# A change to a kernel

A Trainium2 kernel in raw Bass. Each change is traced through the code before it is run; then its result is given, and at the end why.

## The inputs

From the reference program:

~~~python
D_MODEL = 1024
BATCH = 1
SEQ = 2048
DEPTH = 2
DEC_BATCH = 8
DEC_SEQ = 8
PAST_LEN = 2048
PAGE_SIZE = 128
HEAD_DIM = 64
MIX_DIM = D_MODEL
M_HEADS = MIX_DIM // (4 * HEAD_DIM)
R_HEADS = MIX_DIM // (4 * HEAD_DIM)
A_HEADS = MIX_DIM // (2 * HEAD_DIM)
A_KV_HEADS = A_HEADS // 4
M_DIM = M_HEADS * HEAD_DIM
R_DIM = R_HEADS * HEAD_DIM
A_DIM = A_HEADS * HEAD_DIM
A_KV_DIM = A_KV_HEADS * HEAD_DIM
WINDOW = 128
CHUNK = 128
N_BUCKETS = 32
REL_MAX_DIST = 128
ROPE_BASE = 10000.0
NORM_EPS = 1e-6
IN_SPLITS = (M_DIM, M_DIM, M_DIM, M_DIM, M_DIM, M_HEADS, M_HEADS,
             R_DIM, R_DIM, R_DIM, R_DIM,
             A_DIM, A_KV_DIM, A_KV_DIM, A_DIM)
IN_COLS = 5 * M_DIM + 2 * M_HEADS + 4 * R_DIM + 2 * A_DIM + 2 * A_KV_DIM
kernel_name = "hybrid_mlstm_retention_swa_step"
_drawn_inputs = setup_inputs
def setup_inputs(seed: int = 0) -> dict:
    key = jax.random.key(seed)
    ks = jax.random.split(key, 18)
    nrm = jax.random.normal
    f32 = jnp.float32
    gate_base = jnp.stack([jnp.zeros((M_HEADS,), f32), jnp.linspace(3.0, 6.0, M_HEADS, dtype=f32)])
    return {
        "x_prompt": nrm(ks[0], (BATCH, SEQ, D_MODEL), f32),
        "x_sample": nrm(ks[1], (DEC_BATCH, DEC_SEQ, D_MODEL), f32),
        "state_mlstm_C": 0.5 * nrm(ks[2], (DEPTH, DEC_BATCH, M_HEADS, HEAD_DIM, HEAD_DIM), f32),
        "state_mlstm_n": 0.5 * nrm(ks[3], (DEPTH, DEC_BATCH, M_HEADS, HEAD_DIM), f32),
        "state_mlstm_m": 0.5 * nrm(ks[4], (DEPTH, DEC_BATCH, M_HEADS), f32),
        "state_ret_S": 0.5 * nrm(ks[5], (DEPTH, DEC_BATCH, R_HEADS, HEAD_DIM, HEAD_DIM), f32),
        "cache_win_k": nrm(ks[6], (DEPTH, DEC_BATCH, WINDOW, A_KV_HEADS, HEAD_DIM), f32),
        "cache_win_v": nrm(ks[7], (DEPTH, DEC_BATCH, WINDOW, A_KV_HEADS, HEAD_DIM), f32),
        "norm_gain": 1.0 + 0.01 * nrm(ks[8], (DEPTH, D_MODEL), f32),
        "w_in": nrm(ks[9], (DEPTH, D_MODEL, IN_COLS), f32) * D_MODEL ** -0.5,
        "mlstm_gate_bias": gate_base[None] + 0.1 * nrm(ks[10], (DEPTH, 2, M_HEADS), f32),
        "mlstm_norm_gain": 1.0 + 0.01 * nrm(ks[11], (DEPTH, M_DIM), f32),
        "ret_norm_gain": 1.0 + 0.01 * nrm(ks[12], (DEPTH, R_DIM), f32),
        "attn_sinks": 0.5 * nrm(ks[13], (DEPTH, A_HEADS), f32),
        "rel_bias_table": 0.5 * nrm(ks[14], (N_BUCKETS, A_HEADS), f32),
        "w_out": nrm(ks[15], (DEPTH, MIX_DIM, D_MODEL), f32) * MIX_DIM ** -0.5,
        "final_norm_gain": 1.0 + 0.01 * nrm(ks[16], (D_MODEL,), f32),
    }
def setup_inputs(seed=0):
    import zlib
    import numpy as np
    out = dict(_drawn_inputs(seed))
    spreads = {}
    factors = {'norm_gain': 2.835,
     'mlstm_norm_gain': 8.0,
     'ret_norm_gain': 23.487,
     'attn_sinks': 29.943,
     'final_norm_gain': 32.587}
    for name, (base, spread) in spreads.items():
        noise = np.random.default_rng([zlib.crc32(name.encode()), seed]).standard_normal(out[name].shape)
        drawn = base * np.exp(spread * noise) if base else spread * noise
        out[name] = __import__('jax').numpy.asarray(drawn.astype(out[name].dtype))
    for name, factor in factors.items():
        out[name] = (out[name] * factor).astype(out[name].dtype)
    return out
~~~

## The kernel

This version passes the check below. Parts that the changes do not touch are left out, as marked.

~~~python
from contextlib import ExitStack
import numpy as np
import concourse.bass as bass
from concourse import mybir
F32, F16, I32 = mybir.dt.float32, mybir.dt.float16, mybir.dt.int32
ALU = mybir.AluOpType
ACT = mybir.ActivationFunctionType
AX = mybir.AxisListType
D_MODEL, SEQ, DEPTH = 1024, 2048, 2
DEC_BATCH, DEC_SEQ, PAST_LEN = 8, 8, 2048
HD, P = 64, 128
M_HEADS = R_HEADS = 4
A_HEADS, A_KV = 8, 2
WINDOW = CHUNK = 128
# ... lines 15 to 21 left out
MASKED = -1e30
# ... lines 23 to 26 left out
AQ, AK, AV, AZ = 2312, 2824, 2952, 3080
IN_COLS = 3592
BLOCK = {"gates": (MZ, RQ), "mqk": (MQ, MV), "mvo": (MV, MZ), "rqk": (RQ, RV), "rvz": (RV, AQ),
         "akv": (AK, AZ), "aq": (AQ, AK), "az": (AZ, IN_COLS)}
ORDER = ["gates", "mqk", "mvo", "rqk", "rvz", "akv", "aq", "az"]
SAMPLE_ORDER = ["gates", "rqk", "rvz", "akv", "aq", "az", "mqk", "mvo"]
NBLK = len(ORDER)
EARLY = 3
# ... lines 35 to 40 stand in the diff
    at, out = 0, {}
    for name, width in parts:
        out[name] = (at, at + width)
        at += width
# ... lines 45 to 51 stand in the diff
    return 2 * (h % 2) + h // 2
SLOTS = [slot(h) for h in range(4)]
def shape_constants():
    f = np.float32
    c = np.zeros((P, N128), f)
    def put(name, a):
        lo, hi = C128[name]
        a = np.asarray(a, f).reshape(len(a), -1)
        c[:len(a), lo:hi] = a
    log_g = np.log1p(-np.exp2(f(-5.0) - np.arange(R_HEADS, dtype=f))).astype(f)
    def retention(length, chunk, suffix):
        i = np.arange(length)
# ... lines 64 to 66 left out
        d = np.where(ok[:, None, :], np.exp(log_g[None, :, None] * np.maximum(diff, 0)[:, None, :]), 0)
        put("dmat" + suffix, (d.astype(f) * f(QK_SCALE))[:, SLOTS])
        put("mask" + suffix, np.where(ok, 0.0, MASKED))
        pos = (i % chunk).astype(f)
        put("inter" + suffix, np.exp(log_g[None] * (pos[:, None] + f(1))))
        put("tail" + suffix, np.exp(log_g[None] * (f(chunk - 1) - pos[:, None])).astype(f) * f(QK_SCALE))
        full = np.exp(log_g * f(chunk)).astype(f)
        put("full" + suffix, [[full[2 * p + j // HD] for p in range(PAIRS)] for j in range(P)])
    retention(CHUNK, CHUNK, "")
# ... lines 76 to 81 stand in the diff
    put("own", np.arange(TS)[:, None] // DEC_SEQ == np.arange(DEC_BATCH)[None])
    r = np.zeros((4, N4), f)
    def row(name, a):
        lo, hi = C4[name]
        r[:, lo:hi] = a
    h = np.arange(4)[:, None]
    row("parity", h % 2 == np.arange(P)[None] // HD)
    row("pair", h // 2 == np.arange(2)[None])
    row("slot", np.arange(4)[None] == np.array(SLOTS)[:, None])
    row("ones", 1)
    first = (np.arange(TS) % DEC_SEQ == 0)[None]
    row("keep", 1 - first)
    row("drop", np.where(first, MASKED, 0))
    row("row_head", h == (np.arange(P)[None] % 32) // DEC_SEQ)
    dist = 255 - np.arange(TOEP)
    d = np.maximum(dist, 1).astype(f)
    exact = N_BUCKETS // 2
    large = exact + (np.log(d / exact) / np.log(REL_MAX_DIST / exact) * (N_BUCKETS - exact)).astype(np.int32)
    bucket = np.where(dist < exact, dist, np.minimum(large, N_BUCKETS - 1))
    seen = (dist >= 0) & (dist < WINDOW)
    onehot = np.zeros((N_BUCKETS + 1, TOEP), f)
# ... lines 103 to 105 left out
    inv = (f(ROPE_BASE) ** (-np.arange(half, dtype=f) / f(half))).astype(f)
    pos = np.concatenate([np.arange(SEQ), PAST_LEN + np.arange(TS) % DEC_SEQ]).astype(f)
    ang = (pos[:, None] * inv[None]).astype(f)
    cos, sin = np.cos(ang).astype(f), np.sin(ang).astype(f)
    rope = np.concatenate([cos, cos, -sin, sin], axis=1)
    return {"c128": c, "c4": r, "onehot": onehot, "rope": rope}
def build(nc, A, O):
    ctx = ExitStack()
    with ctx:
        part = [""]
        def sb(name, shape, scope=ctx, dtype=F32):
            return scope.enter_context(nc.sbuf_tensor(name + part[0], shape, dtype))
# ... lines 118 to 125 left out
        class Chain:
            def __init__(self, name, steps):
                self.sem, self.steps, self.k = sem(name), steps, 0
            def begin(self, eng, rnd):
                self.eng, self.base, self.k = eng, rnd * self.steps, 0
            def step(self, ins):
# ... lines 132 to 134 left out
            def end(self):
                assert self.k == self.steps, (self.sem, self.k)
# ... lines 137 to 151 left out
        bias = sb("bias", [P, A_HEADS, 2 * WINDOW])
# ... lines 153 to 159 left out
        def const(name, rows=P):
            lo, hi = C128[name]
            return k128[0:rows, lo:hi]
        def const4(name):
            lo, hi = C4[name]
            return k4[:, lo:hi]
        ident = const("ident")
        T01 = ctx.enter_context(nc.psum_tensor("T01", [P, 1024], F32))
        J01 = ctx.enter_context(nc.psum_tensor("J01", [P, 1024], F32))
        W03 = ctx.enter_context(nc.psum_tensor("W03", [P, 2048], F32))
        T = [T01[:, 0:512], T01[:, 512:1024]]
# ... lines 171 to 181 left out
        def load_w(eng, layer, b):
            lo, hi = BLOCK[b]
# ... lines 184 to 265 left out
        def seen(event, layer):
            o = order_of[event]
            return o.sem, layer * len(o.events) + o.events.index(event) + 1
# ... lines 269 to 272 left out
        C = {n: sem("c_" + n) for n in ["max_ready", "max_stored", "max_loaded", "scale_ready", "t", "hi", "lo_dve",
# ... lines 274 to 285 left out
        def sample_part_in(layer, scope):
# ... lines 287 to 304 left out
            qkM = sb("qkM_s", [P, 4, TS], scope)
# ... lines 306 to 320 left out
            big = sq[:].rearrange("p (b e) -> p b e", b=DEC_BATCH)
            pTn = sq[0:DEC_SEQ, :].rearrange("p (t r) -> p t r", t=4)
            ge_all = sb("ge_s", [P, 1280], scope)
            ge = ge_all[0:TS, :]
# ... lines 325 to 352 left out
            with nc.Block() as block:
# ... lines 354 to 409 left out
                def _(pool):
                    for j, b in enumerate(SAMPLE_ORDER):
                        w = BLOCK[b][1] - BLOCK[b][0]
                        for k in range(1, KT, 2):
                            i = KT * (NBLK * layer + j) + k
                            pool.wait_ge(C["hi"], i + 1)
                            nc.gpsimd.tensor_tensor(pair[b][:, k, 1, :], wt[:, i % TRING, 0:w], pair[b][:, k, 0, :],
                                                    ALU.subtract).then_inc(C["lo_pool"], 1)
                    pool.wait_ge(s_evac, NBLK * L1)
                    pool.wait_ge(*seen("keys_psum", layer))
                    own = bc(const("own", TS), HD)
# ... lines 421 to 430 left out
                def _(pe):
# ... lines 432 to 450 left out
                    nc.tensor.transpose(T[0][0:4, TS:2 * TS], PS[:, MF:MF + 4], idt).then_inc(raised("gate_psum"), 1)
# ... lines 452 to 462 left out
                    last_mm.then_inc(raised("mqk_psum"), 1)
# ... lines 464 to 537 left out
                    last_mm.then_inc(raised("r_out_psum"), 1)
# ... lines 539 to 569 left out
                def _(act):
# ... lines 571 to 582 left out
                    nc.scalar.activation(xy, xl, ACT.Exp, scale=-0.5).then_inc(raised("x_rstd"), 1)
# ... lines 584 to 586 left out
                    def evac(i):
                        b = SAMPLE_ORDER[i]
                        act.wait_ge(s_proj, NBLK * layer + i + 1)
                        lo, hi = BLOCK[b]
                        src = J[i % 2][0:TS, 0:hi - lo]
                        scale = out_scale[0:TS, IDX[b]:IDX[b] + 1]
                        def cp(dst, src):
                            return nc.scalar.activation(dst, src, ACT.Copy, scale=scale)
                        if b == "mvo":
                            cp(vaug[:, :, 0:HD], heads(src[:, 0:256]))
                            cp(PS[:, MO:MZ], src[:, 256:512]).then_inc(s_evac, 1)
# ... lines 598 to 600 left out
                        else:
                            cp(PS[:, lo:hi], src).then_inc(s_evac, 1)
                    def scaled(n):
# ... lines 604 to 611 left out
                        nc.scalar.activation(wt[:, i % TRING, 0:region[b].shape[2]], region[b][:, k, :], ACT.Copy,
                                             scale=gs[:, j, k:k + 1]).then_inc(C["t"], 1)
                    scaled(0)
                    for n in range(NBLK * KT):
# ... lines 616 to 620 left out
                        nc.scalar.copy(pair[b][:, k, 0, :], wt[:, i % TRING, 0:region[b].shape[2]]).then_inc(C["hi"], 1)
# ... lines 622 to 624 left out
                    nc.scalar.activation(ge[:, 768:1280], PS[:, AZ:IN_COLS], ACT.Exp, scale=-1.0).then_inc(raised("gexp_z"), 1)
# ... lines 626 to 628 left out
                    nc.scalar.activation(ge[:, 0:256], PS[:, MO:MZ], ACT.Exp, scale=-1.0).then_inc(raised("gexp_o"), 1)
# ... lines 630 to 634 left out
                    nc.scalar.activation(rln, rex, ACT.Ln, bias=1.0).then_inc(raised("rows_ln"), 1)
                    act.wait_ge(*seen("aqk_psum", layer))
                    act.wait_ge(s_evac, NBLK * L1)
                    act.wait_ge(*seen("mqk_psum", layer))
                    nc.scalar.copy(qkM[:].rearrange("p k t -> p (k t)"), B[3][:, 0:256]).then_inc(raised("mqk"), 1)
# ... lines 640 to 642 left out
                    nc.scalar.activation(rE4, rE4, ACT.Exp).then_inc(raised("rows_exp"), 1)
# ... lines 644 to 654 left out
                    nc.scalar.copy(qkR[:].rearrange("p k t -> p (k t)"), T[1][:, 0:256]).then_inc(raised("rqk"), 1)
                    act.wait_ge(*seen("nback_psum", layer))
                    nc.scalar.copy(nb8[:], T[0][0:DEC_BATCH, 0:256]).then_inc(raised("nback"), 1)
                    act.wait_ge(*seen("h_var", layer))
                    act_s.step(nc.scalar.activation(hl, hvar, ACT.Ln))
                    nc.scalar.activation(hy, hl, ACT.Exp, scale=-0.5).then_inc(raised("h_rstd"), 1)
                    act_s.end()
                @block.vector
                def _(dve):
# ... lines 664 to 708 left out
                    for j in range(NBLK):
                        b = SAMPLE_ORDER[j]
                        for k in range(0, KT, 2):
# ... lines 712 to 714 left out
                            dve.wait_ge(C["hi"], i + 1)
                            V.tensor_tensor(pair[b][:, k, 1, :], wt[:, i % TRING, 0:region[b].shape[2]],
                                            pair[b][:, k, 0, :], ALU.subtract).then_inc(C["lo_dve"], 1)
# ... lines 718 to 779 left out
                    V.tensor_tensor(EM, heads(T[1][0:TS, 0:256]), const("mask_s", TS).unsqueeze(1)
                                    .to_broadcast([TS, 4, TS]), ALU.add).then_inc(raised("masked"), 1)
# ... lines 782 to 801 left out
                        st(V.tensor_tensor(nint, B[2 + h % 2][0:TS, 256 + 8 * (h // 2):264 + 8 * (h // 2)], const("own", TS), ALU.mult))
                        st(V.tensor_reduce(nu[:, h, HD:HD + 1], nint, AX.X, ALU.add))
                    nc.vector.memset(dn, 0.0).then_inc(raised("kw"), 1)
                    own = bc(const("own", TS), HD)
# ... lines 806 to 832 left out
                    st(V.tensor_tensor(heads(HH[:, 256:512]), heads(HH[:, 256:512]), bc(const("inter_s", TS), HD), ALU.mult))
                    dve.wait_ge(*seen("r_out_psum", layer))
                    st(V.tensor_tensor(HH[:, 256:512], HH[:, 256:512], B[3][0:TS, 0:256], ALU.add))
                    for p in range(PAIRS):
                        last_op = V.scalar_tensor_tensor(Sst[:, p], Sst[:, p], const("full_s")[:, p:p + 1],
                                                         J[p].rearrange("p (b e) -> p b e", b=DEC_BATCH), ALU.mult, ALU.add)
                    last_op.then_inc(raised("state_r"), 1)
                    st(V.tensor_tensor(HH[:, 0:256], HH[:, 0:256], ge[:, 0:256], ALU.mult))
# ... lines 841 to 848 left out
                    V.tensor_copy(pT[:].rearrange("p t r -> p (t r)"), T[1])
                    V.tensor_copy(pTn.rearrange("p t r -> p (t r)"), T[0][0:DEC_SEQ, :]).then_inc(raised("pT"), 1)
                    dve.wait_ge(*seen("probs", layer))
                    st(V.tensor_tensor(rden, rs, es, ALU.add))
                    st(V.reciprocal(rden, rden))
# ... lines 854 to 858 left out
                    V.tensor_tensor(mix[:, 0:512], HH[:], ge[:, 256:768], ALU.mult)
                    dve.wait_ge(*seen("oT_psum", layer))
                    st(V.tensor_tensor(mix[:, 512:1024], B[0][0:TS, :], ge[:, 768:1280], ALU.mult))
# ... lines 862 to 872 left out
        names = ["x_loaded", "rope_loaded", "mixmr_stored", "mixa_stored", "x_var", "x_rstd", "u_ready",
                 "uT_psum", "uT_hi", "uT_ready",
                 "aqk_psum", "qA_ready", "kA_ready", "kprev_ready", "vprev_ready",
                 "scores_psum", "scores_read", "max_ready", "probs_ready", "pT_psum", "pTa_ready", "pTb_ready",
                 "o_psum", "o_read", "mixa_ready", "proj_done", "proj_evac",
# ... lines 878 to 884 stand in the diff
        c_head = Chain("dve_head", 10)
# ... lines 886 to 905 left out
        def prompt_part_in(layer, scope):
            uT = sb("uT", [P, 2, KT, CHUNK], scope, F16)
            PB = sb("PB", [P, IN_COLS], scope)
# ... lines 909 to 914 left out
            qkM = sb("qkM", [P, 4, P], scope)
            qkR = sb("qkR", [P, 4, P], scope)
            EM = sb("EM", [P, 4, P], scope)[:]
            WR = sb("WR", [P, 4, P], scope)[:]
# ... lines 919 to 924 stand in the diff
            mixa = sb("mixa", [P, 512], scope)
# ... lines 926 to 945 left out
            def bc(a, n):
                return a.unsqueeze(2).to_broadcast([a.shape[0], a.shape[1], n])
# ... lines 948 to 950 left out
                return W03[:, 512:1536].rearrange("p (o r) -> p o r", o=2)[:, :, 0:2 * width]
# ... lines 952 to 957 stand in the diff
            N0 = layer * CHUNKS
            def over_chunks(eng, unit, then=lambda: None):
                unit(N0, 0, None, True, True)
                unit(N0 + 1, 1, "first", True, True)
                with eng.Fori(2, CHUNKS - 1) as c:
                    unit(N0 + c, c, "full", True, True)
                unit(N0 + CHUNKS - 1, CHUNKS - 1, "full", True, False)
                then()
                unit(N0 + CHUNKS, CHUNKS, "full", False, False)
            with nc.Block() as block:
                @block.sync
                def _(sp):
                    NE = N0 + CHUNKS
                    def store_states():
                        sp.wait_ge(E["m_out_read"], NE)
                        sp.wait_ge(E["r_out_read"], NE)
# ... lines 974 to 983 left out
                        for name, col in (("win_k_p", AK), ("win_v_p", AV)):
                            sp.dma_start(O[name][layer, 0].rearrange("w k d -> w (k d)"), PB[:, col:col + P]
                                         ).then_inc(prompt_stored, 16)
                    def unit(n, c, attn, project, more):
# ... lines 988 to 992 left out
                        if attn:
# ... lines 994 to 1000 left out
                        if not project:
# ... lines 1002 to 1016 left out
                def _(pe):
# ... lines 1018 to 1034 left out
                    def unit(n, c, attn, project, more):
                        if attn:
                            pe.wait_ge(E["proj_evac"], NBLK * n)
                            pe.wait_ge(E["rqk_ready"], n)
                            pe.wait_ge(E["wR_ready"], n)
                            for t in range(4):
                                TR(B[0][:, t * P:(t + 1) * P], PB[:, AQ + t * P:AQ + (t + 1) * P], ident)
                            TR(B[1][:, 0:P], PB[:, AK:AK + P], ident).then_inc(E["aqk_psum"], 1)
# ... lines 1043 to 1045 left out
                        if attn:
                            pe.wait_ge(E["qA_ready"], n)
                            pe.wait_ge(E["kA_ready"], n)
                            pe.wait_ge(E["r_out_read"], n)
                            if attn == "full":
                                pe.wait_ge(E["kprev_ready"], n - 1)
                            lo = P if attn == "first" else 0
# ... lines 1053 to 1059 left out
                        if project:
# ... lines 1061 to 1063 left out
                            TR(T[0][0:4, P:2 * P], PB[:, MF:MF + 4], ident).then_inc(E["rows_psum"], 1)
# ... lines 1065 to 1068 left out
                            mm.then_inc(E["mqk_psum"], 1)
# ... lines 1070 to 1080 left out
                        if project:
                            pe.wait_ge(E["rows_ready"], n + 1)
                            pe.wait_ge(E["mqk_ready"], n + 1)
                            MM(T[1], const4("ones"), NB.rearrange("h g t -> h (g t)"), start=True, stop=True)
                            MM(T[0][:, P:P + 2], const4("parity"), dR, start=True, stop=True)
                            TR(T[0][:, 0:P], rowsP[:], ident).then_inc(E["tok_psum"], 1)
# ... lines 1087 to 1099 left out
                        if project:
                            pe.wait_ge(E["mqk_ready"], n + 1)
# ... lines 1102 to 1128 left out
                            wait(pe, E["r_out_read"], n)
# ... lines 1130 to 1140 left out
                            pe.wait_ge(E["wR_ready"], n + 1)
                            pe.wait_ge(E["kt_ready"], n + 1)
                            pe.wait_ge(E["m_out_read"], n + 1)
                            for h in range(R_HEADS):
                                MM(B[3][:, h * HD:(h + 1) * HD], WR[:, slot(h), :], PB[:, RV + h * HD:RV + (h + 1) * HD],
                                   start=True, stop=True)
                            for h in range(R_HEADS):
                                mm = MM(B[3][half(h), 256 + HD * (h // 2):320 + HD * (h // 2)], kt[:, h * HD:(h + 1) * HD],
                                        PB[:, RV + h * HD:RV + (h + 1) * HD], start=True, stop=True)
                            mm.then_inc(E["r_out_psum"], 1)
                    over_chunks(pe, unit)
                @block.scalar
                def _(act):
                    cp, af = nc.scalar.copy, nc.scalar.activation
                    def evac(n, b):
                        i = IDX[b]
                        lo, hi = BLOCK[b]
                        act.wait_ge(E["proj_done"], NBLK * n + i + 1)
                        src = J[i % 2][:, 0:hi - lo]
                        scale = out_scale[:, i:i + 1]
                        def cp(dst, src):
                            return af(dst, src, ACT.Copy, scale=scale)
                        if b == "mvo":
                            cp(vaug[:, :, 0:HD], heads(src[:, 0:256]))
                            cp(PB[:, MO:MZ], src[:, 256:512]).then_inc(E["proj_evac"], 1)
                        elif b == "aq":
                            cp(PB[:, lo:hi].rearrange("p (t k d) -> p k t d", t=4, k=2),
                               src.rearrange("p (k t d) -> p k t d", t=4, k=2)).then_inc(E["proj_evac"], 1)
                        else:
                            cp(PB[:, lo:hi], src).then_inc(E["proj_evac"], 1)
                    def first_norm(n):
                        c_actn.begin(act, n)
                        act.wait_ge(E["x_var"], n + 1)
                        c_actn.step(af(xl, xv, ACT.Ln))
# ... lines 1175 to 1180 stand in the diff
                            for i in range(2):
                                af(half_k(0, i), T[i], ACT.Copy, scale=U_SCALE).then_inc(E["uT_hi"], 1)
                        if attn:
                            act.wait_ge(E["proj_evac"], NBLK * n)
                            wait(act, E["mixa_ready"], n - 1)
                            af(ge[:, 768:1280], PB[:, AZ:IN_COLS], ACT.Exp, scale=-1.0).then_inc(E["gexp_a"], 1)
                            act.wait_ge(E["aqk_psum"], n)
                            cp(qTA[:].rearrange("p k t -> p (k t)"), B[0]).then_inc(E["qA_ready"], 1)
                        if project:
                            wait(act, E["gates_m"], n)
                            evac(n, "gates")
                        if attn:
                            c_acth.begin(act, n - 1)
                            act.wait_ge(E["h_var"], n)
# ... lines 1195 to 1204 stand in the diff
                            for h in range(A_HEADS):
                                op = af(sc[:, h, lo:], sc[:, h, lo:], ACT.Exp, bias=mx[:, h:h + 1], accum_out=rs[:, h:h + 1])
                            op.then_inc(E["probs_ready"], 1)
                        if project:
                            act.wait_ge(E["rows_abs"], n + 1)
                            af(rex, rab, ACT.Exp).then_inc(E["act_rows"], 1)
                            act.wait_ge(E["act_rows"], n + 1)
                            af(rln, rex, ACT.Ln, bias=1.0).then_inc(E["rows_ln"], 1)
# ... lines 1213 to 1215 left out
                            act.wait_ge(E["rows_scan"], n + 1)
                            af(rE2, rM, ACT.Exp, bias=mprev, scale=-1.0)
# ... lines 1218 to 1229 stand in the diff
                            cp(pT[:, 0:4, lo:, :], W03[:, 0:1024].rearrange("p (h s q) -> p h s q", h=4, s=2)[:, :, lo:, :]
                               ).then_inc(E["pTa_ready"], 1)
# ... lines 1232 to 1241 stand in the diff
                            af(ge[:, 512:768], PB[:, RZ:AQ], ACT.Exp, scale=-1.0).then_inc(E["gexp_r"], 1)
                            if attn:
                                act.wait_ge(E["vprev_ready"], n)
# ... lines 1245 to 1251 stand in the diff
                            evac(n, "az")
                    over_chunks(act, unit)
                @block.vector
                def _(dve):
# ... lines 1256 to 1261 left out
                    def norm_rows(n):
                        c_norm.begin(dve, n)
                        st = c_norm.step
# ... lines 1265 to 1276 left out
                    def unit(n, c, attn, project, more):
                        if project:
                            dve.wait_ge(E["uT_psum"], n + 1)
                            for i in range(2):
                                dve.wait_ge(E["uT_hi"], 2 * n + 1 + i)
                                op = V.scalar_tensor_tensor(half_k(1, i), T[i], U_SCALE, half_k(0, i), ALU.mult, ALU.subtract)
                            op.then_inc(E["uT_ready"], 1)
                        if attn:
                            dve.wait_ge(E["aqk_psum"], n)
                            if attn == "full":
# ... lines 1287 to 1289 left out
                            st = c_head.step
                            HR = HH[:, 256:512]
                            dve.wait_ge(E["r_out_psum"], n)
                            st(V.tensor_tensor(by_parity(heads(HR)), parity_banks(256, HD), by_parity(bc(const("inter"), HD)),
                                               ALU.mult))
                            V.tensor_tensor(HR, HR, B[3][:, 0:256], ALU.add)
                            for p in range(PAIRS):
                                op = V.scalar_tensor_tensor(SR[:, p], SR[:, p], const("full")[:, p:p + 1],
                                                            B[3][:, 256 + HD * p:320 + HD * p], ALU.mult, ALU.add)
                            op.then_inc(E["r_out_read"], 1)
                            dve.wait_ge(E["r_out_read"], n)
                            dve.wait_ge(E["h_ready"], n)
                            st(V.tensor_reduce(hsum, heads(HH[:], 8), AX.X, ALU.add))
                            st(V.tensor_scalar(hsum, hsum, -1.0 / HD, None, ALU.mult))
                            st(V.tensor_tensor(heads(HH[:], 8), heads(HH[:], 8), bc(hsum, HD), ALU.add))
# ... lines 1305 to 1311 stand in the diff
                                bank = W03[:, 1024:2048] if kv == 0 else W03[:, 0:1024]
                                V.scalar_tensor_tensor(sc[:, 4 * kv:4 * kv + 4, lo:], heads(bank)[:, :, lo:], QK_SCALE,
                                                       bias[:, 4 * kv:4 * kv + 4, lo:], ALU.mult, ALU.add
# ... lines 1315 to 1317 left out
                            at = c_attn.step
                            at(V.tensor_reduce(mx, sc[:, :, lo:], AX.X, ALU.max))
                            at(V.tensor_tensor(mx, mx, sink[:], ALU.max))
                            at(V.tensor_tensor(sk, sink[:], mx, ALU.subtract))
# ... lines 1322 to 1327 left out
                        if project:
                            c_rows.begin(dve, n)
                            rs_ = c_rows.step
                            dve.wait_ge(E["rows_psum"], n + 1)
                            V.tensor_scalar(ri, T[0][0:4, 0:P], gbias[:, 0:1], None, ALU.add)
                            rs_(V.tensor_scalar(rf, T[0][0:4, P:2 * P], gbias[:, 1:2], None, ALU.add))
                            V.scalar_tensor_tensor(rab, rf, -1.0, rf, ALU.mult, ALU.min).then_inc(E["rows_abs"], 1)
                            dve.wait_ge(E["rows_ln"], n + 1)
                            rs_(V.scalar_tensor_tensor(rlf, rf, 0.0, rln, ALU.min, ALU.subtract))
                            rs_(V.tensor_tensor_scan(rb, const4("ones"), rlf, 0.0, ALU.mult, ALU.add))
                            rs_(V.tensor_tensor(rA, ri, rb, ALU.subtract))
# ... lines 1339 to 1342 left out
                            V.tensor_tensor(NB, rnM.unsqueeze(1).to_broadcast([4, 4, P]), bc(const4("slot"), P), ALU.mult
                                            ).then_inc(E["rows_scan"], 1)
                            c_rows.end()
# ... lines 1346 to 1353 stand in the diff
                                          W03[:, 1024:2048].rearrange("p (h s q) -> p h s q", h=4, s=2)[:, :, lo:, :]
                                          ).then_inc(E["pTb_ready"], 1)
                        if project:
                            dve.wait_ge(E["tok_psum"], n + 1)
                            V.tensor_copy(tok[:], T[0][:, 0:160].rearrange("p (q c) -> p q c", c=32)[:, :, 0:4])
                            V.tensor_tensor(EM, heads(T[1]), const("mask").unsqueeze(1).to_broadcast([P, 4, P]),
# ... lines 1360 to 1362 left out
                            x8, t1, t2 = heads(PB[:, RQ:RV], 8), heads(rt1, 8), heads(rt2, 8)
                            c_rope.begin(dve, n)
                            V.tensor_tensor(t1, x8, ropet[:, 0:HD].unsqueeze(1).to_broadcast([P, 8, HD]), ALU.mult)
                            for s in range(2):
                                a, b = 32 * s, 32 * (1 - s)
                                c_rope.step(V.tensor_tensor(t2[:, :, a:a + 32], x8[:, :, b:b + 32],
                                                            ropet[:, HD + a:HD + a + 32].unsqueeze(1)
                                                            .to_broadcast([P, 8, 32]), ALU.mult))
                            c_rope.end()
                            V.tensor_tensor(x8, t1, t2, ALU.add).then_inc(E["rope_ready"], 1)
# ... lines 1373 to 1378 stand in the diff
                            at(V.reciprocal(rden, rden))
                            c_attn.end()
# ... lines 1381 to 1384 left out
                        if project:
# ... lines 1386 to 1388 left out
                                                   ALU.mult, ALU.mult).then_inc(E["wM_ready"], 1)
# ... lines 1390 to 1396 stand in the diff
                            c_mout.begin(dve, n)
                            mo = c_mout.step
# ... lines 1399 to 1407 left out
                            mo(V.reciprocal(dn, dn))
                            mo(V.tensor_tensor(nu[:, :, 0:HD], nu[:, :, 0:HD], bc(dn, HD), ALU.mult))
                            c_mout.end()
                            if attn:
# ... lines 1412 to 1417 stand in the diff
                                dve.wait_ge(w_out_loaded, 16 * (layer + 1))
                                c_wo.begin(dve, layer)
                                c_wo.step(V.tensor_reduce(wo_max8, w_out_sb, AX.X, ALU.max, apply_absolute_value=True))
# ... lines 1421 to 1432 stand in the diff
                    G = nc.gpsimd
                    one = const("one").to_broadcast([P, P])
                    def load_w_out(n):
# ... lines 1436 to 1445 stand in the diff
                            wait(pool, E["mixmr_stored"], 16 * (n - 1))
                            pool.wait_ge(E["gates_m"], n)
# ... lines 1448 to 1455 stand in the diff
                                load_w_out(n)
                        if attn:
                            pool.wait_ge(E["o_psum"], n)
                            G.tensor_tensor(vprev[:], PB[:, AV:AV + P], one, ALU.mult).then_inc(E["vprev_ready"], 1)
                            pool.wait_ge(E["o_read"], n)
# ... lines 1461 to 1467 stand in the diff
                                            ).then_inc(E["gates_r"], 1)
                    over_chunks(pool, unit)
        Q = {n: sem("o_" + n) for n in ["mixT_psum", "mixT_hi", "mixT", "y_psum", "y_added", "y_ready", "var", "rstd", "tok_scale", "mix_scaled"]}
# ... lines 1471 to 1480 left out
        def output_part_in(layer, scope):
# ... lines 1482 to 1512 left out
            def over_tiles(eng, step, counts=lambda t, b, turn: None):
                def one(t):
# ... lines 1515 to 1523 left out
            with nc.Block() as block:
# ... lines 1525 to 1534 left out
                def _(sp):
# ... lines 1536 to 1541 left out
                    def step(t, b, turn, rows, c):
# ... lines 1543 to 1559 left out
                def _(pe):
# ... lines 1561 to 1567 left out
                    def step(t, b, turn, rows, _):
# ... lines 1569 to 1584 left out
                def ahead(eng, scale, convert, evac, rest):
                    def step(t, b, turn, rows, row):
# ... lines 1587 to 1598 left out
                def _(act):
# ... lines 1600 to 1607 left out
                    def rest(t, b, turn, rows):
                        if last_layer:
# ... lines 1610 to 1612 left out
                            nc.scalar.activation(y[0:rows], l[0:rows], ACT.Exp, scale=-0.5).then_inc(Q["rstd"], 1)
                            c_outa.end()
                    def scale(t, b, turn, rows):
                        act.wait_ge(Q["tok_scale"], K0 + t + 1)
                        nc.scalar.activation(mixl[b % 2][0:rows, :], mixl[b % 2][0:rows, :], ACT.Copy,
                                             scale=tk[0:rows, 2:3]).then_inc(Q["mix_scaled"], 1)
# ... lines 1619 to 1625 left out
                def _(dve):
# ... lines 1627 to 1664 left out
                    def scale(t, b, turn, rows):
# ... lines 1666 to 1688 left out
                    def convert(first, end):
                        for k in range(first, end):
                            dve.wait_ge(wo_hi_ready, KT * layer + k + 1)
                            V.scalar_tensor_tensor(wo_lo[:, k, :], w_out_sb[:, k, :], wo_s, wo_hi[:, k, :], ALU.mult,
                                                   ALU.subtract).then_inc(wo_lo_ready, 1)
# ... lines 1694 to 1709 left out
def kernel(**inputs):
# ... lines 1711 to 1714 left out
    for name in _INS:
        a = np.ascontiguousarray(inputs[name])
        arrays["in_" + name] = a
        ins[name] = nc.dram_tensor("in_" + name, a.shape, mybir.dt.from_np(a.dtype), kind="ExternalInput").ap()
    for name, a in shape_constants().items():
        arrays["const_" + name] = a
        ins[name] = nc.dram_tensor("const_" + name, a.shape, F32, kind="ExternalInput").ap()
# ... lines 1722 to 1726 left out
~~~

## The check

Each version is built for the chip and then run in the instruction-level simulator with its race detector on. The run must end, and the outputs must be finite and agree with the reference within bounds. A version can fail by a data race, a semaphore race, a deadlock, NaN or inf, wrong values, a read of memory that it has not written, or a refusal by the build. The simulator fills memory that was never written with NaN and refuses most reads of bytes that still belong to an earlier tile.

## Change 1, to the kernel above

~~~diff
--- before.py
+++ after.py
@@ -35,6 +35,7 @@
 IDX = {b: i for i, b in enumerate(ORDER)}
 U_SCALE = 2.0 ** 10
 EXPONENT = 0x7F800000
+GATE_MAX = 1e30
 TINY = 1e-28
 TOEP = 384
 def layout(parts):
@@ -45,7 +46,7 @@
     return out, at
 C128, N128 = layout([("ident", 128), ("mask", 128), ("dmat", 512), ("inter", 4), ("tail", 4), ("full", 2),
                      ("mask_s", 64), ("dmat_s", 256), ("inter_s", 4), ("tail_s", 4), ("full_s", 2),
-                     ("own", 8), ("one", 1), ("pick", 128)])
+                     ("own", 8), ("one", 1), ("big", 1), ("pick", 128)])
 C4, N4 = layout([("parity", 128), ("pair", 2), ("slot", 4), ("ones", 128), ("keep", 64), ("drop", 64),
                  ("row_head", 128)])
 def slot(h):
@@ -76,6 +77,7 @@
     retention(TS, DEC_SEQ, "_s")
     put("ident", np.eye(P))
     put("one", np.ones(P))
+    put("big", np.full(P, GATE_MAX))
     i = np.arange(P)
     put("pick", (i[:, None, None] // 32 == i[None, None, :32] // 8) & (i[:, None, None] % 8 == i[None, None, :32] % 8)
         & (i[:, None, None] % 32 // 8 == np.arange(4)[None, :, None]))
@@ -878,7 +880,7 @@
                  "rows_psum", "rows_abs", "rows_ln", "rows_scan", "rows_exp", "rows_ready", "tok_psum", "em_masked",
                  "em_ready", "mqk_psum", "mqk_ready", "mS_psum", "wM_ready", "m_inter_read", "kw_ready",
                  "m_out_psum", "m_out_read", "rope_ready", "kt_ready", "rqk_psum", "rqk_ready", "rS_psum",
-                 "wR_ready", "r_out_psum", "r_out_read", "gexp_m", "gexp_r", "gexp_a", "ginv_m", "ginv_r", "ginv_a",
+                 "wR_ready", "r_out_psum", "r_out_read", "gexp_m", "gexp_r", "gexp_a", "gate_caps", "gate_firsts", "gate_inverses",
                  "gates_m", "gates_r", "gates_a", "h_ready", "h_var", "h_rstd", "h_normed", "mixmr_ready", "act_rows", "rows_zero"]
         E = {n: sem(n) for n in names}
         c_norm = Chain("dve_norm", 7)
@@ -919,6 +921,7 @@
             kw = sb("kw", [P, 256], scope)
             kt = sb("kt", [P, 256], scope)
             ge = sb("ge", [P, 1280], scope)
+            gr = sb("gr", [P, 1280], scope)
             nu = sb("nu", [P, 4, HD + 1], scope)
             HH = sb("HH", [P, 512], scope)
             mixmr = sb("mixmr", [P, 512], scope)
@@ -952,6 +955,9 @@
             def parity_banks(at, width):
                 return W03[:, 512:1536].rearrange("p (o r) -> p o r", o=2)[:, :, at:at + 2 * width] \
                     .rearrange("p o (i c) -> p o i c", i=2)
+            GATES = {"m": (0, 512), "r": (512, 768), "a": (768, 1280)}
+            def gate_turn(n, which, steps, step):
+                return steps * (3 * n + "mra".index(which)) + step
             def half_k(s, i):
                 return uT[:, s, 4 * i:4 * i + 4, :].rearrange("p k t -> p (k t)")
             x_rows = A["x_prompt"][0] if layer == 0 else x1
@@ -1175,6 +1181,14 @@
                         af(xy, xl, ACT.Exp, scale=-0.5).then_inc(E["x_rstd"], 1)
                         c_actn.end()
                     first_norm(N0)
+                    def gate_log(n, which):
+                        lo, hi = GATES[which]
+                        act.wait_ge(E["gate_caps"], gate_turn(n, which, 1, 1))
+                        af(gr[:, lo:hi], ge[:, lo:hi], ACT.Ln, bias=1.0).then_inc(E["gate_firsts"], 1)
+                    def gate_first(n, which):
+                        lo, hi = GATES[which]
+                        act.wait_ge(E["gate_firsts"], gate_turn(n, which, 2, 1))
+                        af(gr[:, lo:hi], gr[:, lo:hi], ACT.Exp, scale=-1.0).then_inc(E["gate_firsts"], 1)
                     def unit(n, c, attn, project, more):
                         if project:
                             act.wait_ge(E["uT_psum"], n + 1)
@@ -1195,10 +1209,12 @@
                             c_acth.step(af(hl, hvar, ACT.Ln))
                             af(hy, hl, ACT.Exp, scale=-0.5).then_inc(E["h_rstd"], 1)
                             c_acth.end()
+                            gate_log(n - 1, "a")
                         if project:
                             wait(act, E["kw_ready"], n)
                             evac(n, "mqk")
                         if attn:
+                            gate_first(n - 1, "a")
                             act.wait_ge(E["max_ready"], n)
                             af(es, sk, ACT.Exp)
                             lo = P if attn == "first" else 0
@@ -1218,12 +1234,12 @@
                             af(rE3, rmt, ACT.Exp, scale=-1.0)
                             cp(cA, rA)
                             af(rE4, rA, ACT.Exp, bias=nML).then_inc(E["rows_exp"], 1)
+                            act.wait_ge(E["mqk_psum"], n + 1)
+                            cp(qkM[:].rearrange("p k t -> p (k t)"), T[1]).then_inc(E["mqk_ready"], 1)
                             act.wait_ge(E["proj_evac"], NBLK * n + 3)
                             if attn:
                                 act.wait_ge(E["mixmr_ready"], n)
                             af(ge[:, 0:512], PB[:, MO:MI], ACT.Exp, scale=-1.0).then_inc(E["gexp_m"], 1)
-                            act.wait_ge(E["mqk_psum"], n + 1)
-                            cp(qkM[:].rearrange("p k t -> p (k t)"), T[1]).then_inc(E["mqk_ready"], 1)
                         if attn:
                             act.wait_ge(E["pT_psum"], 2 * n - 1)
                             lo = 1 if attn == "first" else 0
@@ -1232,10 +1248,12 @@
                         if project:
                             wait(act, E["kt_ready"], n)
                             evac(n, "rqk")
+                            gate_log(n, "m")
                             act.wait_ge(E["em_masked"], n + 1)
                             for h in range(M_HEADS):
                                 op = af(EM[:, slot(h), :], EM[:, slot(h), :], ACT.Exp, bias=tA[:, h:h + 1])
                             op.then_inc(E["em_ready"], 1)
+                            gate_first(n, "m")
                             wait(act, E["gates_r"], n)
                             evac(n, "rvz")
                             act.wait_ge(E["proj_evac"], NBLK * n + 5)
@@ -1245,7 +1263,9 @@
                             evac(n, "akv")
                             act.wait_ge(E["rqk_psum"], n + 1)
                             cp(qkR[:].rearrange("p k t -> p (k t)"), B[0]).then_inc(E["rqk_ready"], 1)
+                            gate_log(n, "r")
                             evac(n, "aq")
+                            gate_first(n, "r")
                             if more:
                                 first_norm(n + 1)
                             wait(act, E["gates_a"], n)
@@ -1305,7 +1325,6 @@
                             st(V.tensor_tensor(sq, HH[:], HH[:], ALU.mult))
                             st(V.tensor_reduce(hvar, heads(sq, 8), AX.X, ALU.add))
                             V.tensor_scalar(hvar, hvar, 1.0 / HD, EPS, ALU.mult, ALU.add).then_inc(E["h_var"], 1)
-                            gate_inverse(n - 1, "a", 768, 1280)
                             lo = P if attn == "first" else 0
                             for kv in range(A_KV):
                                 dve.wait_ge(E["scores_psum"], 2 * n - 1 + kv)
@@ -1346,8 +1365,8 @@
                             dve.wait_ge(E["rows_exp"], n + 1)
                             V.tensor_copy(mprev, rmt[:, P - 1:P])
                             V.tensor_scalar(dR, const4("pair"), rE2[:, P - 1:P], None, ALU.mult).then_inc(E["rows_ready"], 1)
-                            gate_inverse(n, "m", 0, 512)
                         if attn:
+                            gate_inverse(n - 1, "a")
                             dve.wait_ge(E["pT_psum"], 2 * n)
                             lo = 1 if attn == "first" else 0
                             V.tensor_copy(pT[:, 4:8, lo:, :],
@@ -1373,6 +1392,7 @@
                             dve.wait_ge(E["em_masked"], n + 1)
                             V.scalar_tensor_tensor(heads(kw[:]), heads(PB[:, MK:MV]), QK_SCALE, bc(tE4, HD),
                                                    ALU.mult, ALU.mult).then_inc(E["kw_ready"], 1)
+                            gate_inverse(n, "m")
                         if attn:
                             dve.wait_ge(E["probs_ready"], n)
                             at(V.tensor_tensor(rden, rs, es, ALU.add))
@@ -1390,7 +1410,6 @@
                             V.tensor_tensor(by_parity(nu[:]), parity_banks(256, HD + 1),
                                             by_parity(bc(tE2, HD + 1)), ALU.mult
                                             ).then_inc(E["m_inter_read"], 1)
-                            gate_inverse(n, "r", 512, 768)
                             dve.wait_ge(E["rope_ready"], n + 1)
                             V.tensor_tensor(heads(kt[:]), heads(PB[:, RK:RV]), bc(const("tail"), HD), ALU.mult
                                             ).then_inc(E["kt_ready"], 1)
@@ -1412,6 +1431,7 @@
                                 dve.wait_ge(E["mixmr_ready"], n)
                             V.tensor_tensor(heads(HH[:, 0:256]), nu[:, :, 0:HD], heads(ge[:, 0:256]), ALU.mult
                                             ).then_inc(E["h_ready"], 1)
+                            gate_inverse(n, "r")
                             if more:
                                 norm_rows(n + 1)
                             else:
@@ -1421,12 +1441,14 @@
                                 V.tensor_reduce(wo_max, wo_max8, AX.X, ALU.max).then_inc(wo_max_ready, 1)
                             dve.wait_ge(E["rS_psum"], n + 1)
                             V.tensor_tensor(slots(WR), slot_banks(P), slots(heads(const("dmat"))), ALU.mult).then_inc(E["wR_ready"], 1)
-                    def gate_inverse(n, which, lo, hi):
-                        i = "mra".index(which)
-                        dve.wait_ge(E["gexp_" + which], n + 1)
-                        V.tensor_scalar(ge[:, lo:hi], ge[:, lo:hi], 1.0, None, ALU.add).then_inc(E["ginv_" + which], 1)
-                        dve.wait_ge(E["ginv_" + which], 2 * n + 1)
-                        V.reciprocal(ge[:, lo:hi], ge[:, lo:hi]).then_inc(E["ginv_" + which], 1)
+                    def gate_inverse(n, which):
+                        lo, hi = GATES[which]
+                        y, y0 = ge[:, lo:hi], gr[:, lo:hi]
+                        dve.wait_ge(E["gate_firsts"], gate_turn(n, which, 2, 2))
+                        V.scalar_tensor_tensor(y, y, 1.0, y0, ALU.add, ALU.mult).then_inc(E["gate_inverses"], 1)
+                        dve.wait_ge(E["gate_inverses"], gate_turn(n, which, 2, 1))
+                        V.scalar_tensor_tensor(y, y, 2.0, y0, ALU.subtract, ALU.mult, reverse0=True
+                                               ).then_inc(E["gate_inverses"], 1)
                     over_chunks(dve, unit)
                 @block.gpsimd
                 def _(pool):
@@ -1436,10 +1458,14 @@
                         pool.wait_ge(E["proj_done"], NBLK * n + IDX["mvo"] + 1)
                         pool.dma_start(w_out_sb, A["w_out"][layer].rearrange("(k p) n -> p k n", p=P)
                                        ).then_inc(w_out_loaded, 16)
+                    def gate_cap(n, which):
+                        lo, hi = GATES[which]
+                        pool.wait_ge(E["gexp_" + which], n + 1)
+                        G.tensor_tensor(ge[:, lo:hi], ge[:, lo:hi], const("big").to_broadcast([P, hi - lo]), ALU.min
+                                        ).then_inc(E["gate_caps"], 1)
                     def unit(n, c, attn, project, more):
                         if attn:
-                            pool.wait_ge(E["ginv_a"], 2 * n)
-                            G.tensor_tensor(ge[:, 768:1280], ge[:, 768:1280], PB[:, AZ:IN_COLS], ALU.mult).then_inc(E["gates_a"], 1)
+                            gate_cap(n - 1, "a")
                             pool.wait_ge(E["scores_psum"], 2 * n)
                             G.tensor_tensor(kTA[:, 0:P], kTA[:, P:2 * P], one, ALU.mult).then_inc(E["kprev_ready"], 1)
                             pool.wait_ge(E["h_normed"], n)
@@ -1448,8 +1474,13 @@
                             pool.wait_ge(E["gates_r"], n)
                             G.tensor_tensor(mixmr[:], HH[:], ge[:, 256:768], ALU.mult).then_inc(E["mixmr_ready"], 1)
                         if project:
+                            gate_cap(n, "m")
+                        if attn:
+                            pool.wait_ge(E["gate_inverses"], gate_turn(n - 1, "a", 2, 2))
+                            G.tensor_tensor(ge[:, 768:1280], ge[:, 768:1280], PB[:, AZ:IN_COLS], ALU.mult).then_inc(E["gates_a"], 1)
+                        if project:
                             c_pool.begin(pool, n)
-                            pool.wait_ge(E["ginv_m"], 2 * n + 2)
+                            pool.wait_ge(E["gate_inverses"], gate_turn(n, "m", 2, 2))
                             c_pool.step(G.tensor_tensor(ge[:, 256:512], ge[:, 256:512], PB[:, MZ:MI], ALU.mult))
                             G.tensor_tensor(ge[:, 256:512], ge[:, 256:512], head_g[:, 0:256], ALU.mult).then_inc(E["gates_m"], 1)
                             if not more:
@@ -1461,7 +1492,8 @@
                             pool.wait_ge(E["gates_a"], n)
                             G.tensor_tensor(mixa[:], mixa[:], ge[:, 768:1280], ALU.mult).then_inc(E["mixa_ready"], 1)
                         if project:
-                            pool.wait_ge(E["ginv_r"], 2 * n + 2)
+                            gate_cap(n, "r")
+                            pool.wait_ge(E["gate_inverses"], gate_turn(n, "r", 2, 2))
                             c_pool.step(G.tensor_tensor(ge[:, 512:768], ge[:, 512:768], PB[:, RZ:AQ], ALU.mult))
                             c_pool.end()
                             G.tensor_tensor(ge[:, 512:768], ge[:, 512:768], head_g[:, 256:512], ALU.mult
~~~

### Trace

1. Hunks in order:
   - New constant `GATE_MAX = 1e30`; one `"big"` column in C128, so k128 grows by 4 bytes per partition, and `put("big", ...)` fills all 128 rows.
   - Names: `ginv_m/r/a` give way to `gate_caps`, `gate_firsts`, `gate_inverses`. Three leave, three arrive.
   - New buffer `gr` [P,1280] fp32, 5120 bytes. `GATES` and `gate_turn` are added.
   - Scalar: `gate_log` (Ln of ge+1 into gr), `gate_first` (Exp(-gr) in place), placed for a(n-1), m(n), r(n). The `qkM` copy from T[1] moves ahead of the `gexp_m` exp.
   - Vector: `gate_inverse` becomes two scalar_tensor_tensor operations. a moves behind the rows, m behind `kw_ready`, r behind `h_ready`.
   - GpSimd: `gate_cap` (min with big) for a, m, r. The product of gate a moves behind `mixmr_ready` and cap m.

2. Are the shared counts consistent? Caps: `gate_turn(n,w,1,1)` = 3n+i+1. The GpSimd order is cap m(0), r(0) in unit 0, then a(0), m(1), r(1) in unit 1, giving values 1, 2, 3, 4, 5. The waits for m(0), r(0), a(0), m(1) are 1, 2, 3, 4. A middle trip, n=7: a(6) waits 21, m(7) 22, r(7) 23. At the end with CHUNKS=16, unit 16 does only a(15), value 48. Layer 1 starts at N0=16, and m(16) waits 49. These agree.

3. `gate_firsts` and `gate_inverses` use 2(3n+i)+step. Scalar order: log a, first a, log m, first m, log r, first r, with no interleaving. m(0) gives 1, 2; r(0) 3, 4; a(0) 5, 6; m(1) 7, 8. Vector follows a, m, r as well. Each semaphore is raised by one engine, whose successive increments are separated by waits. The top value is 192 for two layers. No foreign increment can meet a wait.

4. Arithmetic. With e = min(exp(-z), 1e30), gr = exp(-ln(1+e)) ≈ 1/(1+e). The first Vector step gives (e+1)*y0 ≈ 1, and the second, with `reverse0=True`, gives (2-y)*y0, a Newton step. At e=1e30, 1/(1+e) is 1e-30, a normal number, and its product with 1+e is about 1. A Ln/Exp error of 1e-5 squares away. No inf or NaN comes from this. Whether the builder's scalar_tensor_tensor takes `reverse0` is not printed.

5. Operand legality. The cap has both inputs and its output in SBUF, so GpSimd touches no PSUM. `const("big")` is [P,1] broadcast to 512, the same form as `one`. It lies in `k128`, filled from `c128` by the host array. All Vector operands start at partition 0, so the mismatched-quadrant hazard does not arise.

6. Order over `ge`. `gexp_m` → cap waits `gexp_m` n+1 → log waits caps → Exp waits firsts step 1 → Vector waits step 2 → second step waits inverses step 1 → GpSimd waits `gate_turn(n,"m",2,2)`. In this chain every same-engine read after write has its own wait; by the Trainium skill's page on VectorE perf modes, the drain alone does not make such a read safe.

7. Can `gate_log(n)` overwrite `gr` while Vector still reads chunk n-1? For m: the log follows the exp that waits `mixmr_ready` n. That product follows `gates_r` n, and GpSimd had earlier waited both m(n-1) inverse steps. For r, `gates_r` n follows its inverse. For a, the exp waits `mixa_ready` n-1, behind `gates_a` n-1 and its inverse. All three orders hold.

8. Vector's `h_ready` product reads ge[:,0:256], written by the second m step. Between them lie `c_mout` steps, each chained on completion of later Vector instructions, in a strict FIFO engine; this holds in unit 0 too, which has no attention.

9. Waits lost with the removed blocks: Vector no longer waits `gexp_a/m/r`. Could they have protected `sc` or `hvar`? Scalar's reads in unit n-1 end before `uT_hi` of unit n, which Vector waits first in every unit that projects. Within the unit, `rows_exp`, `probs_ready` and `h_rstd` cover the shared tiles. GpSimd's lost `ginv_a` wait stood directly before the gate a product, which now has its own.

10. The moved `qkM` copy: is PE done reading the old qkM? Scalar already waited `h_var` n, behind `r_out_psum` n, PE's last matmul of the previous unit. T[1] is valid by `mqk_psum` n+1. The exp keeps its `mixmr_ready` wait.

11. Deadlock, gate a in unit n. GpSimd cap a is its first item and needs `gexp_a` n, issued by Scalar before log a. To arrive there GpSimd needs the r(n-1) inverse, done at the end of Vector's previous unit. First a comes before `max_ready`, and Vector takes inverse a after the rows, which Scalar reaches with `max_ready` already given. No cycle.

12. Gate m. Vector stops after `kw_ready` for first m. Scalar needs `em_masked` (Vector gave it earlier), cap m, and evac rqk. Cap m needs `mixmr_ready` (via `h_normed`, before the rows) and `gexp_m`. It stands before GpSimd's wait on inverse a, so nothing turns back. Could proj rqk on PE need a later Vector event? `wM_ready` is ruled out if it reads the exponentiated EM, since evac rqk precedes `em_ready` on Scalar. An `o_read` wait before proj rqk would matter, but those PE lines are left out.

13. Gate r. GpSimd reaches cap r after `o_psum`, `o_read`, `gates_a`. `o_read` sits in Vector's attention part, apparently before `wM_ready`, so behind inverse m but before inverse r; its line is left out. Scalar's log r waits that cap after `vprev_ready`, which GpSimd gives earlier. First r also stands behind evac aq. Could proj aq need `wR_ready` n+1, which Vector raises after inverse r? Before the change, for a unit with `more`, `wR_ready` came behind `norm_rows(n+1)`, which needs Scalar's `first_norm(n+1)`, itself behind evac aq. So proj aq cannot depend on it. Vector's inverse r precedes `norm_rows`, and Scalar's first r precedes `first_norm`, consistent on both sides. `h_ready` is raised before inverse r.

14. PB reuse. evac rvz waits `gates_r` n, evac az waits `gates_a` n, evac gates waits `gates_m` n, each raised after the GpSimd product that reads PB. For az, the product now stands later but before `mixa`, and Scalar reaches that wait last.

15. Space. `gr` adds 5120 bytes to the prompt scope. The total cannot be formed, with most allocations left out; some risk stays.

16. Weighing. No printed line yields a race, a cycle or a bad value. The riskiest new access is `gate_log` overwriting `gr`, closed by `mixmr_ready`/`mixa_ready` ahead of each new exp. Residual risk is space, the `reverse0` argument, and an unseen PE wait. The forecast is that the version passes.

Verdict before the run: it passes the check (chance of passing: 80 in 100).

### Result

The version was refused by the build.

~~~text
AssertionError: tensor_tensor on nc.gpsimd: min with in0 dt.float32, in1 dt.float32 and out dt.float32 has no Pool-engine datapath: with a floating-point out the Pool engine runs only pow, or add, subtract and mult on floating-point inputs (neuron-cc: NCC_IBIR766 "the Pool engine only supports pow/add/subtract/mult for float TensorTensor", or NCC_IXCG966 / NCC_IXCG083 when in0 is a 32- or 64-bit integer); use nc.vector.tensor_tensor
  line 1501, in _: over_chunks(pool, unit)
  line 966, in over_chunks: unit(N0, 0, None, True, True)
  line 1477, in unit: gate_cap(n, "m")
  line 1464, in gate_cap: G.tensor_tensor(ge[:, lo:hi], ge[:, lo:hi], const("big").to_broadcast([P, hi - lo]), ALU.min
~~~

## Trying a fix

The build refuses `gate_cap`: a `tensor_tensor` on `nc.gpsimd` with `ALU.min`, both inputs and output float32. With a floating-point output that engine runs only pow, or add, subtract and mult in a `tensor_tensor`. Step 5 checked memory spaces and broadcast form, not the operation. `gate_cap(n, "m")` in unit N0 is merely the first call; caps r and a carry the same fault. The minimum can move to Vector, as the message suggests, without blocking it. Scalar's `gate_log` for a precedes the exponentials that Vector's `rows_exp` wait needs, so cap a cannot stand beside inverse a; it goes after `h_var`, the old inverse's place. Cap r returns likewise, after `m_inter_read`. Cap m can stand directly before inverse m, since `gexp_m` and log m need nothing later from Vector.

~~~diff
--- before.py
+++ after.py
@@ -1326,4 +1326,5 @@
                             st(V.tensor_reduce(hvar, heads(sq, 8), AX.X, ALU.add))
                             V.tensor_scalar(hvar, hvar, 1.0 / HD, EPS, ALU.mult, ALU.add).then_inc(E["h_var"], 1)
+                            gate_cap(n - 1, "a")
                             lo = P if attn == "first" else 0
                             for kv in range(A_KV):
@@ -1393,4 +1394,5 @@
                             V.scalar_tensor_tensor(heads(kw[:]), heads(PB[:, MK:MV]), QK_SCALE, bc(tE4, HD),
                                                    ALU.mult, ALU.mult).then_inc(E["kw_ready"], 1)
+                            gate_cap(n, "m")
                             gate_inverse(n, "m")
                         if attn:
@@ -1411,4 +1413,5 @@
                                             by_parity(bc(tE2, HD + 1)), ALU.mult
                                             ).then_inc(E["m_inter_read"], 1)
+                            gate_cap(n, "r")
                             dve.wait_ge(E["rope_ready"], n + 1)
                             V.tensor_tensor(heads(kt[:]), heads(PB[:, RK:RV]), bc(const("tail"), HD), ALU.mult
@@ -1442,4 +1445,9 @@
                             dve.wait_ge(E["rS_psum"], n + 1)
                             V.tensor_tensor(slots(WR), slot_banks(P), slots(heads(const("dmat"))), ALU.mult).then_inc(E["wR_ready"], 1)
+                    def gate_cap(n, which):
+                        lo, hi = GATES[which]
+                        dve.wait_ge(E["gexp_" + which], n + 1)
+                        V.tensor_tensor(ge[:, lo:hi], ge[:, lo:hi], const("big").to_broadcast([P, hi - lo]), ALU.min
+                                        ).then_inc(E["gate_caps"], 1)
                     def gate_inverse(n, which):
                         lo, hi = GATES[which]
@@ -1459,12 +1467,6 @@
                         pool.dma_start(w_out_sb, A["w_out"][layer].rearrange("(k p) n -> p k n", p=P)
                                        ).then_inc(w_out_loaded, 16)
-                    def gate_cap(n, which):
-                        lo, hi = GATES[which]
-                        pool.wait_ge(E["gexp_" + which], n + 1)
-                        G.tensor_tensor(ge[:, lo:hi], ge[:, lo:hi], const("big").to_broadcast([P, hi - lo]), ALU.min
-                                        ).then_inc(E["gate_caps"], 1)
                     def unit(n, c, attn, project, more):
                         if attn:
-                            gate_cap(n - 1, "a")
                             pool.wait_ge(E["scores_psum"], 2 * n)
                             G.tensor_tensor(kTA[:, 0:P], kTA[:, P:2 * P], one, ALU.mult).then_inc(E["kprev_ready"], 1)
@@ -1474,6 +1476,4 @@
                             pool.wait_ge(E["gates_r"], n)
                             G.tensor_tensor(mixmr[:], HH[:], ge[:, 256:768], ALU.mult).then_inc(E["mixmr_ready"], 1)
-                        if project:
-                            gate_cap(n, "m")
                         if attn:
                             pool.wait_ge(E["gate_inverses"], gate_turn(n - 1, "a", 2, 2))
@@ -1493,5 +1493,4 @@
                             G.tensor_tensor(mixa[:], mixa[:], ge[:, 768:1280], ALU.mult).then_inc(E["mixa_ready"], 1)
                         if project:
-                            gate_cap(n, "r")
                             pool.wait_ge(E["gate_inverses"], gate_turn(n, "r", 2, 2))
                             c_pool.step(G.tensor_tensor(ge[:, 512:768], ge[:, 512:768], PB[:, RZ:AQ], ALU.mult))
~~~

Vector takes the minimum and still raises `gate_caps` in the order m(0), r(0), a(0), m(1), so every `gate_turn` wait keeps its value. Scalar's log waits for the cap, and Vector's inverse waits for Scalar, which orders the accesses to `ge`. No space is added. The new risk is a cycle through left-out waits, small because caps a and r stand where Vector formerly waited for the same exponentials. A race hidden behind the build refusal weighs more. Chance of passing: 80 in 100.

The patched version passed the check.

The run confirms that the minimum builds on Vector, and that the new waits and counts pass the check; the patched version was not run on a chip. The patch cures the fault and keeps the cap, the `big` column and the Newton step. It gives up having GpSimd do the cap beside Vector's work. No run tested the three places of `gate_cap` singly, and the claim that cap m needs nothing later from Vector rests partly on left-out lines.

## Why change 1 failed

The rule that decides the case comes from the message: whether GpSimd can run a float32 `tensor_tensor` depends on its ALU operation, and a minimum is not among the permitted ones. Before the change no minimum was applied to `ge`: Vector did the add and the reciprocal, and GpSimd only multiplied in the gates. The change was the first to give GpSimd an operation outside that list.

On a chip. The build refuses this version, so no program exists and nothing reaches a chip.

The trace in hindsight. Step 5 fell short: what it states is true, but it does not establish that the cap is legal. It checked the cap's memories and the broadcast: "the same form as `one`", "so GpSimd touches no PSUM". The operation was never tested against the engine. It was assumed that an operand form legal for `one` is legal with any ALU operation.

The printed code gave the contrast. Every printed GpSimd `tensor_tensor` of the passing kernel uses `ALU.mult` or `ALU.subtract`, `one` included, while a minimum stands on Vector, as in `V.scalar_tensor_tensor(rab, rf, -1.0, rf, ALU.mult, ALU.min)`. The contrast raises the question; the list of permitted operations is in the message.

Step 16 named the `gr` overwrite as the riskiest access and so passed over the only new kind of Pool instruction. Step 4's open point, `reverse0=True`, and step 15's, the space for `gr`, are settled by the patched version, which keeps both. The counts in steps 2 and 3 hold on a recount.

To carry over. When a change adds an elementwise instruction to GpSimd, check the ALU operation together with the input and output dtypes, apart from memory and shape. A float32 `tensor_tensor` with min is refused there, though the same operands with mult build.
